# A change to a kernel

A Trainium2 kernel in Tile for eight cores. Each change is traced through the code before it is run; then its result is given, and at the end why.

## The reference

~~~python
import jax, jax.numpy as jnp
from jax import lax
import numpy as np
D_MODEL = 2048
BATCH = 1
SEQ = 256
DEPTH = 1
CONF_WIDTH = D_MODEL // 2
CONF_KERNEL = 31
SCONV_WIDTH = D_MODEL // 2
SCONV_KERNEL = 3
HEAD_DIM = 64
N_Q_HEADS = (D_MODEL // 2) // HEAD_DIM
N_KV_HEADS = 4
Q_WIDTH = N_Q_HEADS * HEAD_DIM
KV_WIDTH = N_KV_HEADS * HEAD_DIM
WINDOW = 128
BLOCK = 128
N_BRANCH = 3
D_FF = 4 * D_MODEL
RMS_EPS = 1e-6
LN_EPS = 1e-5
IN_SPLITS = (CONF_WIDTH, CONF_WIDTH,
             SCONV_WIDTH, SCONV_WIDTH, SCONV_WIDTH,
             Q_WIDTH, KV_WIDTH, KV_WIDTH,
             N_BRANCH * D_MODEL)
IN_WIDTH = sum(IN_SPLITS)
kernel_name = "hybrid_conformer_shortconv_swa_sink_block"
def rmsnorm(x, g):
    xf = x.astype(jnp.float32)
    y = xf * lax.rsqrt(jnp.mean(xf * xf, axis=-1, keepdims=True) + RMS_EPS)
    return y.astype(x.dtype) * g
def layernorm(x, g, b):
    xf = x.astype(jnp.float32)
    mu = jnp.mean(xf, axis=-1, keepdims=True)
    var = jnp.mean(jnp.square(xf - mu), axis=-1, keepdims=True)
    y = (xf - mu) * lax.rsqrt(var + LN_EPS)
    return y.astype(x.dtype) * g + b
def causal_depthwise_conv(x, w):
    k, c = w.shape
    return lax.conv_general_dilated(
        x, w[:, None, :].astype(x.dtype), window_strides=(1,),
        padding=((k - 1, 0),), dimension_numbers=("NWC", "WIO", "NWC"),
        feature_group_count=c)
def split_columns(u):
    outs, start = [], 0
    for width in IN_SPLITS:
        outs.append(u[..., start:start + width])
        start += width
    return outs
def sliding_window_sink_attention(q, k, v, sinks):
    b, s, _ = q.shape
    nb = s // BLOCK
    grp = N_Q_HEADS // N_KV_HEADS
    qb = q.reshape(b, nb, BLOCK, N_KV_HEADS, grp, HEAD_DIM)
    def band(t):
        t = t.reshape(b, s, N_KV_HEADS, HEAD_DIM)
        prev = jnp.pad(t, ((0, 0), (BLOCK, 0), (0, 0), (0, 0)))[:, :s]
        prev = prev.reshape(b, nb, BLOCK, N_KV_HEADS, HEAD_DIM)
        cur = t.reshape(b, nb, BLOCK, N_KV_HEADS, HEAD_DIM)
        return jnp.concatenate([prev, cur], axis=2)
    kb, vb = band(k), band(v)
    scores = jnp.einsum("bnqhgd,bnkhd->bnhgqk", qb, kb,
                        preferred_element_type=jnp.float32) * (HEAD_DIM ** -0.5)
    blk = jnp.arange(nb)
    qpos = blk[:, None, None] * BLOCK + jnp.arange(BLOCK)[None, :, None]
    kpos = (blk[:, None, None] - 1) * BLOCK + jnp.arange(2 * BLOCK)[None, None, :]
    diff = qpos - kpos
    valid = (diff >= 0) & (diff < WINDOW) & (kpos >= 0)
    scores = jnp.where(valid[None, :, None, None], scores, -jnp.inf)
    sink = sinks.astype(jnp.float32).reshape(1, 1, N_KV_HEADS, grp, 1, 1)
    m = jnp.maximum(jnp.max(scores, axis=-1, keepdims=True), sink)
    p = jnp.exp(scores - m)
    denom = jnp.sum(p, axis=-1, keepdims=True) + jnp.exp(sink - m)
    probs = (p / denom).astype(v.dtype)
    out = jnp.einsum("bnhgqk,bnkhd->bnqhgd", probs, vb)
    return out.reshape(b, s, Q_WIDTH)
def setup_float32(seed: int = 0) -> dict:
    key = jax.random.key(0)
    ks = jax.random.split(key, 20)
    f32 = jnp.float32
    def nrm(k, shape, scale):
        return jax.random.normal(k, shape, f32) * scale
    return {
        "x": nrm(ks[0], (BATCH, SEQ, D_MODEL), 1.0),
        "norm_mix_g": 1.0 + nrm(ks[1], (DEPTH, D_MODEL), 0.02),
        "w_in": nrm(ks[2], (DEPTH, D_MODEL, IN_WIDTH), D_MODEL ** -0.5),
        "gate_b": nrm(ks[3], (DEPTH, N_BRANCH, D_MODEL), 0.02),
        "conf_dw": nrm(ks[4], (DEPTH, CONF_KERNEL, CONF_WIDTH), CONF_KERNEL ** -0.5),
        "conf_ln_g": 1.0 + nrm(ks[5], (DEPTH, CONF_WIDTH), 0.02),
        "conf_ln_b": nrm(ks[6], (DEPTH, CONF_WIDTH), 0.02),
        "w_conf_out": nrm(ks[7], (DEPTH, CONF_WIDTH, D_MODEL), CONF_WIDTH ** -0.5),
        "sconv_w": nrm(ks[8], (DEPTH, SCONV_KERNEL, SCONV_WIDTH), SCONV_KERNEL ** -0.5),
        "w_sconv_out": nrm(ks[9], (DEPTH, SCONV_WIDTH, D_MODEL), SCONV_WIDTH ** -0.5),
        "sinks": nrm(ks[10], (DEPTH, N_Q_HEADS), 0.5),
        "w_attn_out": nrm(ks[11], (DEPTH, Q_WIDTH, D_MODEL), Q_WIDTH ** -0.5),
        "w_mix_out": nrm(ks[12], (DEPTH, D_MODEL, D_MODEL), D_MODEL ** -0.5),
        "norm_ffn_g": 1.0 + nrm(ks[13], (DEPTH, D_MODEL), 0.02),
        "w_up": nrm(ks[14], (DEPTH, D_MODEL, D_FF), D_MODEL ** -0.5),
        "w_down": nrm(ks[15], (DEPTH, D_FF, D_MODEL), D_FF ** -0.5),
        "final_g": 1.0 + nrm(ks[16], (D_MODEL,), 0.02),
    }
def reference_float32(x, norm_mix_g, w_in, gate_b, conf_dw, conf_ln_g, conf_ln_b, w_conf_out,
              sconv_w, w_sconv_out, sinks, w_attn_out, w_mix_out, norm_ffn_g,
              w_up, w_down, final_g):
    b, s, d = x.shape
    for l in range(DEPTH):
        h = rmsnorm(x, norm_mix_g[l])
        u = h @ w_in[l]
        a_val, a_gate, b_gate, c_gate, b_h, q, k, v, g = split_columns(u)
        a = a_val * jax.nn.sigmoid(a_gate)
        a = causal_depthwise_conv(a, conf_dw[l])
        a = jax.nn.silu(layernorm(a, conf_ln_g[l], conf_ln_b[l]))
        y_a = a @ w_conf_out[l]
        sc = causal_depthwise_conv(c_gate * b_h, sconv_w[l])
        y_b = (b_gate * sc) @ w_sconv_out[l]
        y_c = sliding_window_sink_attention(q, k, v, sinks[l]) @ w_attn_out[l]
        gates = jax.nn.sigmoid(g.reshape(b, s, N_BRANCH, d) + gate_b[l])
        merged = gates[:, :, 0] * y_a + gates[:, :, 1] * y_b + gates[:, :, 2] * y_c
        x = x + merged @ w_mix_out[l]
        h = rmsnorm(x, norm_ffn_g[l])
        x = x + jnp.square(jax.nn.relu(h @ w_up[l])) @ w_down[l]
    return rmsnorm(x, final_g)
_drawn_inputs = setup_float32
def setup_float32(seed=0):
    import zlib
    import numpy as np
    out = dict(_drawn_inputs(seed))
    spreads = {}
    factors = {'norm_mix_g': 2.852,
     'gate_b': 8.0,
     'conf_ln_g': 60.392,
     'conf_ln_b': 64.0,
     'sinks': 64.0,
     'norm_ffn_g': 11.644,
     'final_g': 8.469}
    for name, (base, spread) in spreads.items():
        noise = np.random.default_rng([zlib.crc32(name.encode()), seed]).standard_normal(out[name].shape)
        drawn = base * np.exp(spread * noise) if base else spread * noise
        out[name] = __import__('jax').numpy.asarray(drawn.astype(out[name].dtype))
    for name, factor in factors.items():
        out[name] = (out[name] * factor).astype(out[name].dtype)
    return out
def setup_inputs():
    return {k: jnp.asarray(v).astype(jnp.bfloat16) for k, v in setup_float32(0).items()}
def reference(**inputs):
    out = reference_float32(**{k: v.astype(jnp.float32) for k, v in inputs.items()})
    return jax.tree.map(lambda v: v.astype(jnp.bfloat16), out)
~~~

## The kernel

This version passes the check below. Lines that stand in the diff are not repeated here, as marked.

~~~python
from concourse import mybir
import concourse.bass as bass
from concourse.libnrt import PhysicalAddress, get_dma_mask_from_physical, logical_to_physical_core_id
C8 = ("core_a", "core_b", "hbm")
D8 = ("hbm", "core_a", "core_b")
G = [list(range(8))]
BF = mybir.dt.bfloat16
F32 = mybir.dt.float32
I32 = mybir.dt.int32
AF = mybir.ActivationFunctionType
OP = mybir.AluOpType
AX = mybir.AxisListType
ET = mybir.EngineType
BLK = [4 * (r % 2) + r // 2 for r in range(8)]
def input_shard_spec():
    chan = (None, None, C8)
    dcol = (None, None, D8)
    return {
        "x": (None, None, "hbm"), "norm_mix_g": (None, "hbm"), "w_in": (None, "hbm", None),
# ... lines 20 to 26 stand in the diff
    return logical_to_physical_core_id(log % 128, arm.node_id_4)
def kernel(tc, ins, outs):
    with tc.sbuf_pool(name="w", bufs=1) as P, tc.psum_pool(name="ps", bufs=1) as PS:
        with tc.manual_schedule(engines={ET.PE, ET.Activation, ET.DVE, ET.SP, ET.Pool}):
            _body(tc, tc.nc, ins, outs, P, PS)
def _body(tc, nc, ins, outs, P, PS):
    def T(shape, dt, name, tag=None):
        return P.tile(shape, dt, name=name, tag=tag or name, bufs=1)
    def ps(shape, tag, dt=F32, name=None):
        return PS.tile(shape, dt, name=name or tag, tag=tag, bufs={"u": 4, "a": 2, "b": 2}[tag])
    V, S, E = nc.vector, nc.scalar, nc.tensor
    SYNC = mybir.DependencyInfo(mybir.DependencyClass.Sync, mybir.DependencyReason.DATA)
    recent = []
    def after(inst, other):
        tc.add_manual_dep(inst.ins, other.ins.name, SYNC, reason="load pacing")
    def load(dst, src, gate=None, depth=3):
        i = nc.sync.dma_start(dst, src)
        if len(recent) >= depth:
            after(i, recent[-depth])
        if gate is not None:
            after(i, gate)
        recent.append(i)
# ... lines 49 to 58 stand in the diff
    ident = T([128, 128], BF, "ident")
    V.tensor_copy(ident[:], identf[:])
    eps = T([128, 1], F32, "eps")
    V.memset(eps[:], 1e-6)
    wrm = T([128, 1], F32, "wrm")
    S.activation(wrm[:], eps[:], AF.Sqrt)
    ones8 = T([128, 128], F32, "ones8")
    V.memset(ones8[:], 1.0)
    apad = T([128, 30 + 256], BF, "apad")
    V.memset(apad[:, 0:30], 0.0)
    cpad = T([128, 258], BF, "cpad")
    V.memset(cpad[:, 0:2], 0.0)
    pq_ = nc.sync.partition_id() & 6
    def narrow(name, base):
        t = T([128, 8, 256], BF, name)
# ... lines 74 to 89 stand in the diff
    snk = T([128, 2], BF, "snk")
    nc.sync.dma_start(snk[:], ins["sinks"][:, :].broadcast_to((128, 2)))
# ... lines 92 to 103 stand in the diff
            load(wo[:, i, 4 * j:4 * j + 4], w[0, 512 * j:512 * j + 512].rearrange("(k p) c -> p k c", p=128))
    wm = T([128, 16, 256], BF, "wm")
    for i in range(4):
        load(wm[:, 4 * i:4 * i + 4], ins["w_mix_out"][0, 512 * i:512 * i + 512].rearrange("(k p) c -> p k c", p=128))
    xo = T([128, 2, 256], BF, "xo")
    load(xo[:], ins["x"][0, :, bass.ds(pq_ * 128, 256)].rearrange("(t p) c -> p t c", p=128))
    wu = T([128, 16, 1024], BF, "wu")
    for f in range(4):
# ... lines 112 to 131 stand in the diff
            s = next(sems)
            inc = cc.remote_dma_broadcast_einops(dst, src, remote_sem=s, **kw)
            cc.wait_inc(s, inc, acquire=[dst])
# ... lines 135 to 141 stand in the diff
                dst = _peer(arm, r ^ 1)
# ... lines 143 to 167 stand in the diff
        S.activation(junk[:], xt[:, 0], AF.Square, accum_out=ssp[:, 0:1])
        V.scalar_tensor_tensor(junk2[:], xt[:, 1], 1.0, xt[:, 1], OP.mult, OP.mult, accum_out=ssp[:, 1:2])
        swap([(ssr[:], ssp[:])])
        nx = iter(range(NX))
        def pair_mm(w, rhs, lo=None):
            p = ps([128, 2, 256], "u")
            for h in range(2):
                for k in range(8):
                    l = w[:, k, 128 * h:128 * h + 128] if lo is None else w[:, k, 256 * h + lo:256 * h + lo + 128]
                    E.matmul(p[:, h], l, rhs[:, k], start=k == 0, stop=k == 7)
            i = next(nx)
            S.copy(snd[:, i], p[:, bass.ds(1 - apar, 1)].rearrange("p o c -> p (o c)"))
            return p[:, bass.ds(vpar, 1)].rearrange("p o c -> p (o c)"), i
        def swapi(*pp):
            swap([(rcv[:, i], snd[:, i]) for _, i in pp])
        def pair_sum(out, pp):
# ... lines 184 to 189 stand in the diff
        S.activation(wrm[:], eps[:], AF.Tanh)
        V.reciprocal(rs[:], rs[:])
        dg = T([128, 2, 128], F32, "dg")
        for t in range(2):
            V.tensor_scalar(dg[:, t], identf[:], rs[:, t:t + 1], None, OP.mult)
        pvl = pair_mm(wval, hT)
        swapi(pvl)
        prs = ps([128, 256], "b")
# ... lines 198 to 216 stand in the diff
        ik = next(nx)
        S.copy(snd[:, ik], pk_[:])
        swapi(pq, (None, ik))
        mask = T([128, 3, 128], BF, "mask")
        nc.gpsimd.memset(mask[:], 0.0)
        for j in (0, 2):
            nc.gpsimd.affine_select(out=mask[:, j], in_=mask[:, j], compare_op=OP.is_ge, fill=-1e30, base=0, pattern=[[-1, 128]], channel_multiplier=1)
        nc.gpsimd.affine_select(out=mask[:, 1], in_=mask[:, 1], compare_op=OP.is_gt, fill=-1e30, base=0, pattern=[[1, 128]], channel_multiplier=-1)
        tg = T([128, 256], F32, "tg")
        ug = T([128, 256], F32, "ug")
        uv = T([128, 256], F32, "uv")
        pair_sum(ug[:], pg)
        V.tensor_tensor(ug[:], ug[:], rsb[:], OP.mult)
        S.activation(tg[:], ug[:], AF.Tanh, scale=0.5)
        hN = T([128, 8, 256], BF, "hN")
        for j in range(2):
            V.tensor_tensor(hN[:, 4 * j:4 * j + 4], hT[:, 4 * j:4 * j + 4], rsb[:].unsqueeze(1).broadcast_to((128, 4, 256)), OP.mult)
        pair_sum(uv[:], pvl)
        V.tensor_tensor(uv[:], uv[:], rsb[:], OP.mult)
        V.scalar_tensor_tensor(apad[:, 30:], tg[:], 1.0, uv[:], OP.add, OP.mult)
        uq = T([128, 256], F32, "uq")
        qT = T([128, 256], BF, "qT")
        pair_sum(uq[:], pq)
        V.tensor_tensor(qT[:], uq[:], rsb[:], OP.mult)
        uk = T([128, 256], F32, "uk", tag="uq2")
# ... lines 242 to 255 stand in the diff
        V.tensor_scalar(nsnk[:], snk4[:].rearrange("p a b -> p (a b)"), -1.0, None, OP.mult)
        csb = T([128, 256], F32, "csb", tag="uv")
        hsb = T([128, 256], F32, "hsb", tag="uq2")
        bsb = T([128, 256], F32, "bsb")
        pcc = pair_mm(wc, hN)
        pkd = ps([128, 256], "a")
        E.matmul(pkd[:], idd[:], kv[0:64, :], start=True, stop=True)
        kd = T([128, 256], BF, "kd")
        V.tensor_copy(kd[:], pkd[:])
        vs = T([128, 2, 64], BF, "vs")
        pvt = ps([128, 2, 64], "a", BF)
        for j in range(2):
            E.transpose(pvt[:, j], kv[64:128, 128 * j:128 * j + 128], ident[64:128, 64:128])
        S.copy(vs[:], pvt[:])
        ph = pair_mm(wh, hN)
        swapi(pcc, ph)
        sc = []
        for h in range(2):
            hs = slice(64 * h, 64 * h + 64)
            s_ = ps([128, 384], "b")
            E.matmul(s_[:], ident[:], mask[:].rearrange("p a b -> p (a b)"), start=True, stop=False)
            E.matmul(s_[:, 0:128], qT[hs, 0:128], kd[hs, 0:128], start=False, stop=False)
            E.matmul(s_[:, 128:384], qT[hs, 128:256], kd[hs, :], start=False, stop=True)
            sc.append(s_)
        rm = T([128, 4], F32, "rm")
        nm = T([128, 4], F32, "nm")
        es = T([128, 4], F32, "es")
        l = T([128, 4], F32, "l")
        pr_ = T([128, 2, 384], BF, "pr_")
        pn = T([128, 2, 384], BF, "pn")
        HB = [(h, b, lo, hi) for h in range(2) for b, (lo, hi) in enumerate(((0, 128), (128, 384)))]
        for h, b, lo, hi in HB:
            V.tensor_reduce(rm[:, 2 * h + b:2 * h + b + 1], sc[h][:, lo:hi], AX.X, OP.max)
        V.scalar_tensor_tensor(nm[:], rm[:], -0.125, nsnk[:], OP.mult, OP.min)
        V.tensor_tensor(es[:], snk4[:].rearrange("p a b -> p (a b)"), nm[:], OP.add)
        for h, b, lo, hi in HB:
            i = 2 * h + b
            S.activation(pr_[:, h, lo:hi], sc[h][:, lo:hi], AF.Exp, bias=nm[:, i:i + 1], scale=0.125, accum_out=l[:, i:i + 1])
        S.activation(es[:], es[:], AF.Exp)
        pb = pair_mm(wb, hN)
        swapi(pb)
        pair_sum(csb[:], pcc)
        pair_sum(hsb[:], ph)
        V.tensor_tensor(cpad[:, 2:], csb[:], hsb[:], OP.mult)
        V.tensor_tensor(l[:], l[:], es[:], OP.add)
        V.reciprocal(l[:], l[:])
        for h, b, lo, hi in HB:
            i = 2 * h + b
            V.tensor_scalar(pn[:, h, lo:hi], pr_[:, h, lo:hi], l[:, i:i + 1], None, OP.mult)
        pc = ps([128, 256], "b")
        for i in range(31):
            E.matmul(pc[:], dgl[i], apad[:, i:i + 256], start=i == 0, stop=i == 30)
        av = T([128, 512], F32, "av")
        S.copy(av[:, 0:256], pc[:])
        S.activation(av[:, 256:512], pc[:], AF.Square)
        pT = T([128, 6, 128], BF, "pT")
        pp = ps([128, 6, 128], "a", BF)
        for j in range(6):
            E.transpose(pp[:, j], pn[:, j // 3, 128 * (j % 3):128 * (j % 3) + 128], ident[:])
        V.tensor_copy(pT[:], pp[:])
        pair_sum(bsb[:], pb)
        psc = ps([128, 256], "b")
        for i in range(3):
            E.matmul(psc[:], dgs[:, i], cpad[:, i:i + 256], start=i == 0, stop=i == 2)
        sco = T([128, 256], BF, "sco")
        V.tensor_tensor(sco[:], bsb[:], psc[:], OP.mult)
        pst = ps([128, 4], "a")
        for i in range(4):
            E.matmul(pst[:, i:i + 1], av[:, 128 * i:128 * i + 128], ones8[:, 0:1], start=True, stop=True)
        st = T([128, 4], F32, "st")
        V.tensor_copy(st[:], pst[:])
        po = ps([128, 256], "a")
        for h in range(2):
            hs = slice(64 * h, 64 * h + 64)
            E.matmul(po[hs, 0:128], vs[:, 0], pT[:, 3 * h], start=True, stop=True)
            E.matmul(po[hs, 128:256], vs[:, 0], pT[:, 3 * h + 1], start=True, stop=False)
            E.matmul(po[hs, 128:256], vs[:, 1], pT[:, 3 * h + 2], start=False, stop=True)
# ... lines 333 to 349 stand in the diff
        V.tensor_scalar(tot[:], tot[:], 1.0 / 1024, None, OP.mult)
        va = T([128, 2], F32, "va")
        V.tensor_tensor(va[:], tot[:, 0:2], tot[:, 0:2], OP.mult)
        V.tensor_tensor(va[:], tot[:, 2:4], va[:], OP.subtract)
        V.tensor_scalar(va[:], va[:], 0.0, 1e-5, OP.max, OP.add)
        ry = T([128, 2], F32, "ry")
        rt = T([128, 2], F32, "rt")
        vh = T([128, 2], F32, "vh")
        V.tensor_scalar(ry[:].bitcast(I32), va[:].bitcast(I32), 1, None, OP.logical_shift_right)
        V.tensor_scalar(vh[:], va[:], -0.5, None, OP.mult)
        V.tensor_scalar(ry[:].bitcast(I32), ry[:].bitcast(I32), -1.0, float(0x5f3759df), OP.mult, OP.add)
        for _ in range(3):
            V.tensor_tensor(rt[:], ry[:], ry[:], OP.mult)
            V.tensor_tensor(rt[:], rt[:], vh[:], OP.mult)
            V.scalar_tensor_tensor(ry[:], rt[:], 1.5, ry[:], OP.add, OP.mult)
        V.scalar_tensor_tensor(rt[:], tot[:, 0:2], -1.0, ry[:], OP.mult, OP.mult)
        dl = T([128, 2, 2, 128], F32, "dl", tag="rl")
        for t in range(2):
            V.tensor_scalar(dl[:, 0, t], identf[:], ry[:, t:t + 1], None, OP.mult)
            V.tensor_scalar(dl[:, 1, t], identf[:], rt[:, t:t + 1], None, OP.mult)
        gate_fin(2, g2)
        g1 = gate_mm(1)
        pS = ps([128, 512], "b")
        E.matmul(pS[:], ones8[:], dl[:].rearrange("p a b c -> p (a b c)"), start=True, stop=True)
# ... lines 374 to 384 stand in the diff
        S.activation(wrm[:], eps[:], AF.Sqrt)
        ident2 = T([128, 128], BF, "ident2")
        V.tensor_scalar(ident2[:], identf[:], 2.0, None, OP.mult)
        acc = T([128, 3, 2, 128], F32, "acc", tag="hN")
        for t in range(2):
# ... lines 390 to 396 stand in the diff
                V.scalar_tensor_tensor(acc[:, b], gt[:, b, :, ts], 1.0, py[:], OP.add, OP.mult)
                if b == 1:
                    V.tensor_tensor(acc[:, 2], acc[:, 2], acc[:, 1], OP.add)
                if b == 0:
                    V.tensor_tensor(m[:], acc[:, 2], acc[:, 0], OP.add)
            ag(mg[t][:], m[:].rearrange("p a b -> p (a b)"))
# ... lines 403 to 438 stand in the diff
                for o in range(2):
                    f = 2 * f2 + o
# ... lines 441 to 506 stand in the diff
~~~

## The check

Each version is built for the chip and then run in the instruction-level simulator with its race detector on. The run must end, and the outputs must be finite and agree with the reference within bounds. A version can fail by a data race, a semaphore race, a deadlock, NaN or inf, wrong values, a read of memory that it has not written, or a refusal by the build. The simulator fills memory that was never written with NaN and refuses most reads of bytes that still belong to an earlier tile. Tile gives a tile its slot at its first write; tiles of one tag take their slots in the order in which the code first writes them, while other ready work may be reordered; a deadlock over slots is found when the kernel is built.

## Change 1, to the kernel above

~~~diff
--- before.py
+++ after.py
@@ -20,7 +20,7 @@
         "gate_b": dcol, "conf_dw": chan, "sconv_w": chan,
         "conf_ln_g": (None, C8), "conf_ln_b": (None, C8),
         "w_conf_out": dcol, "w_sconv_out": dcol, "w_attn_out": dcol, "w_mix_out": dcol,
-        "w_up": chan, "w_down": (None, C8, None), "sinks": (None, C8), "norm_ffn_g": (None, D8),
+        "w_up": chan, "w_down": dcol, "final_g": (D8,), "sinks": (None, C8), "norm_ffn_g": (None, D8),
     }
 def _peer(arm, rank):
     log = arm.logical - arm.logical % 8 + rank
@@ -49,10 +49,10 @@
         return i
     w_in = ins["w_in"][0]
     xt = T([128, 2, 1024], BF, "xt")
-    for t in range(2):
-        S.dma_start(xt[:, t], ins["x"][0, 128 * t:128 * t + 128])
+    nc.sync.dma_start(xt[:, 0], ins["x"][0, 0:128])
+    S.dma_start(xt[:, 1], ins["x"][0, 128:256])
     rowsA = T([8, 128], BF, "rowsA")
-    nc.sync.dma_start(rowsA[:], ins["norm_mix_g"][0].rearrange("(k p) -> k p", p=128))
+    S.dma_start(rowsA[:], ins["norm_mix_g"][0].rearrange("(k p) -> k p", p=128))
     identf = T([128, 128], F32, "identf")
     nc.gpsimd.memset(identf[:], 0.0)
     nc.gpsimd.affine_select(out=identf[:], in_=identf[:], compare_op=OP.not_equal, fill=1.0, base=0, pattern=[[-1, 128]], channel_multiplier=1)
@@ -74,16 +74,17 @@
         for i in range(2):
             load(t[:, 4 * i:4 * i + 4], w_in[512 * i:512 * i + 512, bass.ds(pq_ * 128 + base, 256)].rearrange("(k p) c -> p k c", p=128))
         return t
-    rowsB = T([44, 128], BF, "rowsB")
+    rowsB = T([13, 128], BF, "rowsB")
+    rowsC = T([31, 128], BF, "rowsC")
+    S.dma_start(rowsC[:], ins["conf_dw"][0])
     wgate = narrow("wgate", 1024)
-    nc.sync.dma_start(rowsB[0:31, :], ins["conf_dw"][0])
     wval = narrow("wval", 0)
-    nc.sync.dma_start(rowsB[31:34, :], ins["sconv_w"][0])
-    nc.sync.dma_start(rowsB[34:40, :], ins["gate_b"][0].rearrange("b (o p) -> (b o) p", p=128))
-    nc.sync.dma_start(rowsB[40:41, :], ins["conf_ln_g"][:, :])
+    nc.sync.dma_start(rowsB[0:3, :], ins["sconv_w"][0])
+    nc.sync.dma_start(rowsB[3:9, :], ins["gate_b"][0].rearrange("b (o p) -> (b o) p", p=128))
+    nc.sync.dma_start(rowsB[9:10, :], ins["conf_ln_g"][:, :])
     wq = narrow("wq", 5120)
-    nc.sync.dma_start(rowsB[41:42, :], ins["conf_ln_b"][:, :])
-    nc.sync.dma_start(rowsB[42:44, :], ins["norm_ffn_g"][0].rearrange("(k p) -> k p", p=128))
+    nc.sync.dma_start(rowsB[10:11, :], ins["conf_ln_b"][:, :])
+    nc.sync.dma_start(rowsB[11:13, :], ins["norm_ffn_g"][0].rearrange("(k p) -> k p", p=128))
     wkv = T([128, 8, 128], BF, "wkv")
     for i, base in enumerate((6144, 6400)):
         load(wkv[:, :, 64 * i:64 * i + 64], w_in[:, bass.ds(pq_ * 32 + base, 64)].rearrange("(k p) c -> p k c", p=128))
@@ -92,12 +93,14 @@
     wc = narrow("wc", 3072)
     wh = narrow("wh", 4096)
     wb = narrow("wb", 2048)
-    wg = T([128, 3, 8, 512], BF, "wg")
+    big = T([128, 18432], BF, "big")
+    wg = big[:, 0:12288].rearrange("p (b k c) -> p b k c", b=3, k=8)
+    wo = big[:, 12288:18432].rearrange("p (b k c) -> p b k c", b=3, k=8)
+    hida = [[big[:, 2048 * (4 * t + f):2048 * (4 * t + f) + 2048].rearrange("p (r c) -> p r c", r=8) for f in range(4)] for t in range(2)]
     for i in (2, 1, 0):
         for h in range(2):
             for j in range(2):
                 load(wg[:, i, 4 * j:4 * j + 4, 256 * h:256 * h + 256], w_in[512 * j:512 * j + 512, bass.ds(pq_ * 128 + 6656 + 2048 * i + 1024 * h, 256)].rearrange("(k p) c -> p k c", p=128))
-    wo = T([128, 3, 8, 256], BF, "wo")
     for i in (2, 1, 0):
         w = ins[("w_conf_out", "w_sconv_out", "w_attn_out")[i]]
         for j in range(2):
@@ -112,20 +115,19 @@
         for i in range(4):
             load(wu[:, 4 * i:4 * i + 4, 256 * f:256 * f + 256], ins["w_up"][0, 512 * i:512 * i + 512, 256 * f:256 * f + 256].rearrange("(k p) c -> p k c", p=128))
     fg = T([128, 256], BF, "fg")
-    for r in range(8):
-        nc.sync.dma_start(fg[16 * r:16 * r + 16, :], ins["final_g"][256 * BLK[r]:256 * BLK[r] + 256].rearrange("(o c) -> o c", o=1).broadcast_to((16, 256)))
+    nc.sync.dma_start(fg[:], ins["final_g"].ap().rearrange("(o c) -> o c", o=1).broadcast_to((128, 256)))
     st_all = T([128, 8, 4], F32, "st_all")
-    e1 = [T([128, 8, 256], BF, f"e1_{i}") for i in range(3)]
+    e1t = [T([128, 2064], BF, f"e1_{i}") for i in range(3)]
+    e1 = [a[:, 0:2048].rearrange("p (r c) -> p r c", r=8) for a in e1t]
+    yo = [a[:].rearrange("p (r c) -> p r c", r=8) for a in e1t]
     mg = [T([128, 8, 256], BF, f"mg{i}") for i in range(2)]
     h2 = [T([128, 8, 256], BF, f"h2{i}") for i in range(2)]
-    x2r = T([128, 512], BF, "x2r")
-    zr = [e1[i][:].rearrange("p a b -> p (a b)") for i in range(2)]
-    yo = mg
+    s2a = T([128, 8, 2], F32, "s2a")
     ssr = T([128, 2], F32, "ssr")
     NX = 13
     snd = T([128, NX, 256], BF, "snd")
     rcv = T([128, NX, 256], BF, "rcv")
-    shared = [st_all[:]] + [a[:] for a in e1 + mg + h2 + [x2r, ssr, rcv]]
+    shared = [st_all[:], big[:]] + [a[:] for a in e1t + mg + h2 + [s2a, ssr, rcv]]
     with tc.collective(replica_groups=G, shared_outs=shared, sems=40) as cc:
         sems = iter(cc.sems)
         def bc(dst, src, **kw):
@@ -135,7 +137,7 @@
         def ag(dst, src):
             bc(dst, src, repeat="R p f -> S p R f")
         def swap(pairs):
-            ss_ = [next(sems) for _ in pairs]
+            sem = next(sems)
             n = 0
             for arm in tc.SwitchCoreId([ET.Pool]):
                 r = arm.logical % 8
@@ -143,25 +145,28 @@
                 pa = PhysicalAddress.from_phys(dst)
                 mask = get_dma_mask_from_physical(_peer(arm, r), dst)
                 n = bin(mask).count("1")
-                for (d, s_), sem in zip(pairs, ss_):
+                for d, s_ in pairs:
                     cc.remote_dma(d, s_, remote_sem=sem, pid=pa.pnc, routing_id=arm.pa.rid, dma_engine_mask=mask)
-            for (d, s_), sem in zip(pairs, ss_):
-                cc.wait_inc(sem, n, acquire=[d])
+            cc.wait_inc(sem, n * len(pairs), acquire=[d for d, _ in pairs])
         vpar = nc.vector.partition_id() & 1
         apar = nc.scalar.partition_id() & 1
-        pr = ps([128, 8], "b", BF)
+        wps = ps([128, 128], "u", BF)
+        for _ in range(22):
+            E.transpose(wps[:], ident[:], ident[:])
+        pr = ps([128, 8], "u", BF)
         E.transpose(pr[:], rowsA[:], ident[0:8, 0:8])
         pva = T([128, 8], F32, "pva")
         V.tensor_copy(pva[:], pr[:])
         hT = T([128, 8, 256], BF, "hT")
         for t in range(2):
             ts = slice(128 * t, 128 * t + 128)
-            p = ps([128, 8, 128], "a", BF)
+            p = ps([128, 5, 128], "a", BF)
+            p3 = ps([128, 3, 128], "b", BF)
             for k in range(8):
-                E.transpose(p[:, k], xt[:, t, 128 * k:128 * k + 128], ident[:])
-            V.tensor_tensor(hT[:, 0:5, ts], p[:, 0:5], pva[:, 0:5].unsqueeze(2).broadcast_to((128, 5, 128)), OP.mult)
+                E.transpose(p[:, k] if k < 5 else p3[:, k - 5], xt[:, t, 128 * k:128 * k + 128], ident[:])
+            V.tensor_tensor(hT[:, 0:5, ts], p[:], pva[:, 0:5].unsqueeze(2).broadcast_to((128, 5, 128)), OP.mult)
             for k in range(5, 8):
-                S.activation(hT[:, k, ts], p[:, k], AF.Copy, scale=pva[:, k:k + 1])
+                S.activation(hT[:, k, ts], p3[:, k - 5], AF.Copy, scale=pva[:, k:k + 1])
         junk = T([128, 1024], BF, "junk")
         junk2 = T([128, 1024], BF, "junk2")
         ssp = T([128, 2], F32, "ssp")
@@ -184,6 +189,10 @@
             V.tensor_tensor(out, pp[0], rcv[:, pp[1]], OP.add)
         pg = pair_mm(wgate, hT)
         swapi(pg)
+        prc = ps([128, 31], "b", BF)
+        E.transpose(prc[:], rowsC[:], ident[0:31, 0:31])
+        cwh = T([128, 31], F32, "cwh")
+        V.tensor_scalar(cwh[:], prc[:], 0.5, None, OP.mult)
         rs = T([128, 2], F32, "rs")
         V.tensor_tensor(rs[:], ssp[:], ssr[:], OP.add)
         S.activation(rs[:], rs[:], AF.Sqrt, scale=1.0 / 2048, bias=eps[:])
@@ -198,19 +207,19 @@
         E.matmul(prs[:], ones8[:], dg[:].rearrange("p a b -> p (a b)"), start=True, stop=True)
         rsb = T([128, 256], F32, "rsb")
         S.copy(rsb[:], prs[:])
-        pr = ps([128, 44], "b", BF)
-        E.transpose(pr[:], rowsB[:], ident[0:44, 0:44])
-        pv = T([128, 44], F32, "pv")
-        pvh = T([128, 44], F32, "pvh")
-        V.tensor_copy(pv[:], pr[:])
-        V.tensor_scalar(pvh[:], pv[:], 0.5, None, OP.mult)
         dgc = T([128, 16, 128], BF, "dgc")
         dgc2 = T([128, 16, 128], BF, "dgc2")
         dgl = [dgc[:, i] if i < 16 else dgc2[:, i - 16] for i in range(31)]
+        for i in range(8):
+            V.tensor_scalar(dgl[i], ident[:], cwh[:, i:1 + i], None, OP.mult)
+        pr = ps([128, 13], "b", BF)
+        pv = T([128, 13], F32, "pv")
+        pvh = T([128, 13], F32, "pvh")
         idd = T([64, 128], BF, "idd")
         nc.gpsimd.tensor_copy(idd[:, 0:64], identf[0:64, 0:64])
         nc.gpsimd.tensor_copy(idd[:, 64:128], identf[0:64, 0:64])
         pq = pair_mm(wq, hT)
+        E.transpose(pr[:], rowsB[:], ident[0:13, 0:13])
         pk_ = ps([128, 256], "u")
         for k in range(8):
             E.matmul(pk_[:], wkv[:, k], hT[:, k], start=k == 0, stop=k == 7)
@@ -242,14 +251,16 @@
         kv = T([128, 256], BF, "kv")
         V.tensor_tensor(uk[:], pk_[:], rcv[:, ik], OP.add)
         V.tensor_tensor(kv[:], uk[:], rsb[:], OP.mult)
-        for i in range(31):
+        V.tensor_copy(pv[:], pr[:])
+        V.tensor_scalar(pvh[:], pv[:], 0.5, None, OP.mult)
+        for i in range(8, 31):
             if i % 2:
-                V.tensor_scalar(dgl[i], ident[:], pvh[:, i:1 + i], None, OP.mult)
+                V.tensor_scalar(dgl[i], ident[:], cwh[:, i:1 + i], None, OP.mult)
             else:
-                S.activation(dgl[i], ident[:], AF.Copy, scale=pvh[:, i:1 + i])
+                S.activation(dgl[i], ident[:], AF.Copy, scale=cwh[:, i:1 + i])
         dgs = T([128, 3, 128], BF, "dgs")
         for i in range(3):
-            V.tensor_scalar(dgs[:, i], ident[:], pv[:, 31 + i:32 + i], None, OP.mult)
+            V.tensor_scalar(dgs[:, i], ident[:], pv[:, i:1 + i], None, OP.mult)
         snk4 = T([128, 2, 2], F32, "snk4")
         V.tensor_copy(snk4[:], snk[:].unsqueeze(2).broadcast_to((128, 2, 2)))
         nsnk = T([128, 4], F32, "nsnk")
@@ -333,17 +344,19 @@
         oT = T([128, 256], BF, "oT")
         V.tensor_copy(oT[:], po[:])
         ag(st_all[:], st[:])
-        ag(e1[1][:], sco[:])
-        ag(e1[2][:], oT[:])
+        ag(e1[1], sco[:])
+        ag(e1[2], oT[:])
         gt = T([128, 3, 2, 256], BF, "gt")
         def gate_mm(b):
-            pp = [pair_mm(wg[:, b], hN, 128 * o) for o in range(2)]
-            swapi(*pp)
+            pp = []
+            for o in range(2):
+                pp.append(pair_mm(wg[:, b], hN, 128 * o))
+                swapi(pp[-1])
             return pp
         def gate_fin(b, pp):
             for o in range(2):
                 pair_sum(ug[:], pp[o])
-                S.activation(gt[:, b, o], ug[:], AF.Tanh, scale=0.5, bias=pvh[:, 34 + 2 * b + o:35 + 2 * b + o])
+                S.activation(gt[:, b, o], ug[:], AF.Tanh, scale=0.5, bias=pvh[:, 3 + 2 * b + o:4 + 2 * b + o])
         g2 = gate_mm(2)
         tot = T([128, 4], F32, "tot")
         V.tensor_reduce(tot[:], st_all[:].rearrange("p r f -> p f r"), AX.X, OP.add)
@@ -374,11 +387,11 @@
         mu = T([128, 256], F32, "mu")
         V.tensor_tensor(mu[:], av[:, 0:256], pS[:, 0:256], OP.mult)
         V.tensor_tensor(mu[:], mu[:], pS[:, 256:512], OP.add)
-        S.activation(tg[:], mu[:], AF.Tanh, scale=pvh[:, 40:41], bias=pvh[:, 41:42])
-        V.tensor_scalar(mu[:], mu[:], pvh[:, 40:41], pvh[:, 41:42], OP.mult, OP.add)
+        S.activation(tg[:], mu[:], AF.Tanh, scale=pvh[:, 9:10], bias=pvh[:, 10:11])
+        V.tensor_scalar(mu[:], mu[:], pvh[:, 9:10], pvh[:, 10:11], OP.mult, OP.add)
         asl = T([128, 256], BF, "asl")
         V.scalar_tensor_tensor(asl[:], tg[:], 1.0, mu[:], OP.add, OP.mult)
-        ag(e1[0][:], asl[:])
+        ag(e1[0], asl[:])
         gate_fin(1, g1)
         g0 = gate_mm(0)
         gate_fin(0, g0)
@@ -390,7 +403,7 @@
             ts = slice(128 * t, 128 * t + 128)
             m = T([128, 2, 128], BF, f"m{t}")
             for b in (2, 1, 0):
-                py = ps([128, 2, 128], "u")
+                py = ps([128, 2, 128], "ab"[b % 2])
                 for o in range(2):
                     for k in range(8):
                         E.matmul(py[:, o], wo[:, b, k, 128 * o:128 * o + 128], e1[b][:, k, ts], start=k == 0, stop=k == 7)
@@ -403,36 +416,24 @@
         x2t = T([128, 2, 256], BF, "x2t")
         xcs = []
         for t in range(2):
-            pm = ps([128, 2, 128], "u")
             hg = T([128, 2, 128], BF, f"hg{t}")
+            xc = T([128, 2, 128], BF, f"xc{t}")
+            pms = []
             for o in range(2):
-                E.matmul(pm[:, o], xo[:, t, 128 * o:128 * o + 128], ident2[:], start=True, stop=False)
+                pm = ps([128, 128], "u")
+                E.matmul(pm[:], xo[:, t, 128 * o:128 * o + 128], ident2[:], start=True, stop=False)
                 for k in range(16):
-                    E.matmul(pm[:, o], wm[:, 2 * BLK[k // 2] + k % 2, 128 * o:128 * o + 128], mg[t][:, k // 2, 128 * (k % 2):128 * (k % 2) + 128], start=False, stop=k == 15)
-                V.tensor_scalar(hg[:, o], pm[:, o], pvh[:, 42 + o:43 + o], None, OP.mult)
+                    E.matmul(pm[:], wm[:, 2 * BLK[k // 2] + k % 2, 128 * o:128 * o + 128], mg[t][:, k // 2, 128 * (k % 2):128 * (k % 2) + 128], start=False, stop=k == 15)
+                V.tensor_scalar(hg[:, o], pm[:], pvh[:, 11 + o:12 + o], None, OP.mult)
+                pms.append(pm)
             ag(h2[t][:], hg[:].rearrange("p a b -> p (a b)"))
-            xc = T([128, 2, 128], BF, f"xc{t}")
-            S.activation(xc[:], pm[:], AF.Copy, scale=0.5)
+            for o in range(2):
+                S.activation(xc[:, o], pms[o][:], AF.Copy, scale=0.5)
             xcs.append(xc)
-        for t in range(2):
-            p = ps([128, 2, 128], "a", BF)
-            for o in range(2):
-                E.transpose(p[:, o], xcs[t][:, o], ident[:])
-            V.tensor_copy(x2t[:, t], p[:].rearrange("p a b -> p (a b)"))
-        bc(x2r[:], x2t[:].rearrange("p a b -> p (a b)"), rearrange="R (S p) f -> S (R p) f")
-        blkf = T([128, 8, 16], F32, "blkf")
-        V.tensor_reduce(blkf[:, 0], identf[:].rearrange("p (c t) -> p t c", t=16), AX.X, OP.add)
-        for i in range(1, 8):
-            V.tensor_copy(blkf[:, i], blkf[:, 0])
-        sel = T([128, 8, 128], BF, "sel")
-        V.memset(sel[:], 0.0)
-        for cb in range(8):
-            V.tensor_copy(sel[:, cb, 16 * cb:16 * cb + 16], blkf[:, 0])
-        blk = blkf[:].rearrange("p a b -> p (a b)")
-        hid = [T([128, 8, 128], BF, f"hid{t}", tag=["junk", "junk2"][t]) for t in range(2)]
         rl = T([128, 2, 2, 128], F32, "rl")
+        hid = [T([128, 2, 128], BF, f"hid{i}") for i in range(2)]
         jk = T([128, 256], BF, "jk")
-        rs2 = []
+        s2p = T([128, 2], F32, "s2p")
         for t in range(2):
             for f2 in range(4):
                 pu = ps([128, 2, 128], "u")
@@ -441,66 +442,54 @@
                     for k in range(16):
                         E.matmul(pu[:, o], wu[:, 2 * BLK[k // 2] + k % 2, 128 * f:128 * f + 128], h2[t][:, k // 2, 128 * (k % 2):128 * (k % 2) + 128], start=k == 0, stop=k == 15)
                 S.activation(rl[:, f2 % 2], pu[:], AF.Relu)
-                V.scalar_tensor_tensor(hid[t][:, 2 * f2:2 * f2 + 2], pu[:], 0.0, rl[:, f2 % 2], OP.max, OP.mult)
-                if t == 0 and f2 == 3:
+                hh = hid[f2 % 2]
+                V.scalar_tensor_tensor(hh[:], pu[:], 0.0, rl[:, f2 % 2], OP.max, OP.mult)
+                ag(hida[t][f2], hh[:].rearrange("p a b -> p (a b)"))
+                if t == 0 and f2 == 0:
                     for t2 in range(2):
-                        s2 = T([128, 1], F32, f"s2{t2}")
-                        S.activation(jk[:], x2r[:, 256 * t2:256 * t2 + 256], AF.Square, accum_out=s2[:])
-                        p = ps([128, 1], "b")
-                        E.matmul(p[:], blk, s2[:], start=True, stop=True)
-                        r = T([128, 1], F32, f"rs2{t2}")
-                        V.tensor_scalar(r[:], p[:], 1.0 / 2048, 1e-6, OP.mult, OP.add)
-                        V.reciprocal(r[:], r[:])
-                        rs2.append(r)
-        zts = [T([128, 2048], BF, f"zts{t}", tag=["xt", "hT"][t]) for t in range(2)]
-        wd = []
-        for i in range(8):
-            w = T([128, 2048], BF, f"wd{i}", tag=["wgate", "wval", "wq", "wc", "wh", "wb", "dgc", "dgc2"][i])
-            load(w[:], ins["w_down"][0, 128 * i:128 * i + 128])
-            wd.append(w)
-        def down(t, n):
-            pd = ps([128, 512], "u")
-            for f in range(8):
-                E.matmul(pd[:], hid[t][:, f], wd[f][:, 512 * n:512 * n + 512], start=f == 0, stop=f == 7)
-            z = zts[t][:, 512 * n:512 * n + 512]
-            V.tensor_copy(z[:, 0:256], pd[:, 0:256])
-            S.copy(z[:, 256:512], pd[:, 256:512])
-            bc(zr[t][:, 512 * n:512 * n + 512], z, rearrange="R (S p) f -> S (R p) f")
-        def red(pz, t, n):
-            for cb in (2 * n, 2 * n + 1):
-                E.matmul(pz[:], sel[:, BLK.index(cb)], zr[t][:, 256 * cb:256 * cb + 256], start=cb == 0, stop=cb == 7)
-        def fin(pz, t):
+                        p = ps([128, 2, 128], "a", BF)
+                        for o in range(2):
+                            E.transpose(p[:, o], xcs[t2][:, o], ident[:])
+                        V.tensor_copy(x2t[:, t2], p[:].rearrange("p a b -> p (a b)"))
+                        S.activation(jk[:], x2t[:, t2], AF.Square, accum_out=s2p[:, t2:t2 + 1])
+                if t == 0 and f2 == 1:
+                    ag(s2a[:], s2p[:])
+        rs2 = T([128, 2], F32, "rs2")
+        V.tensor_reduce(rs2[:], s2a[:].rearrange("p r f -> p f r"), AX.X, OP.add)
+        V.tensor_scalar(rs2[:], rs2[:], 1.0 / 2048, 1e-6, OP.mult, OP.add)
+        V.reciprocal(rs2[:], rs2[:])
+        wd = [[None, None] for _ in range(4)]
+        wdv = ins["w_down"][0].rearrange("(r f p) c -> p f r c", f=8, p=128)
+        tags = iter(["wgate", "wval", "wq", "wc", "wh", "wb", "dgc", "dgc2"])
+        for f2 in range(4):
+            for o in range(2):
+                w = T([128, 8, 256], BF, f"wd{f2}{o}", tag=next(tags))
+                for j in range(2):
+                    load(w[:, 4 * j:4 * j + 4], wdv[:, 2 * f2 + o, 4 * j:4 * j + 4])
+                wd[f2][o] = w
+        for t in range(2):
+            pz = ps([128, 256], "b")
+            for f2 in range(4):
+                for r in range(8):
+                    for o in range(2):
+                        E.matmul(pz[:], hida[t][f2][:, r, 128 * o:128 * o + 128], wd[f2][o][:, r], start=f2 + r + o == 0, stop=f2 == 3 and r == 7 and o == 1)
             x3 = T([128, 256], F32, f"x3{t}", tag=["ug", "tg"][t])
-            V.scalar_tensor_tensor(x3[:], pz[:], rs2[t][:], x2r[:, 256 * t:256 * t + 256], OP.mult, OP.add)
-            s3 = T([128, 1], F32, f"s3{t}")
-            S.activation(jk[:], x3[:], AF.Square, accum_out=s3[:])
-            p = ps([128, 1], "b")
-            E.matmul(p[:], blk, s3[:], start=True, stop=True)
-            r = T([128, 1], F32, f"r3{t}")
-            S.activation(r[:], p[:], AF.Sqrt, scale=1.0 / 2048, bias=eps[:])
-            V.reciprocal(r[:], r[:])
-            y = T([128, 256], BF, f"y{t}")
-            V.scalar_tensor_tensor(y[:], x3[:], r[:], fg[:], OP.mult, OP.mult)
-            ag(yo[t][:], y[:])
-        def store(t):
-            for r in range(8):
-                (nc.sync if r % 2 or t == 0 else S).dma_start(
-                    out=outs[0][0, 128 * t:128 * t + 128, 256 * BLK[r]:256 * BLK[r] + 256].rearrange("(r t) c -> t r c", t=16),
-                    in_=yo[t][16 * r:16 * r + 16])
-        pz0 = ps([128, 256], "b")
-        pz1 = ps([128, 256], "a")
-        for n in range(4):
-            down(0, n)
-        down(1, 0)
-        for n in range(4):
-            red(pz0, 0, n)
-        down(1, 1)
-        fin(pz0, 0)
-        down(1, 2)
-        red(pz1, 1, 0)
-        down(1, 3)
-        for n in range(1, 4):
-            red(pz1, 1, n)
-        fin(pz1, 1)
-        store(0)
-    store(1)
+            V.scalar_tensor_tensor(x3[:], pz[:], rs2[:, t:t + 1], x2t[:, t], OP.mult, OP.add)
+            yp = T([128, 129], F32, f"yp{t}")
+            S.activation(jk[:], x3[:], AF.Square, accum_out=yp[:, 128:129])
+            V.tensor_tensor(yp[:, 0:128].bitcast(BF), x3[:], fg[:], OP.mult)
+            ag(yo[t], yp[:].bitcast(BF))
+            r3 = T([128, 1], F32, f"r3{t}")
+            V.tensor_reduce(r3[:], yo[t][:, :, 256:258].bitcast(F32).rearrange("p r f -> p f r"), AX.X, OP.add)
+            S.activation(r3[:], r3[:], AF.Sqrt, scale=1.0 / 2048, bias=eps[:])
+            V.reciprocal(r3[:], r3[:])
+            ot = T([128, 2048], BF, f"ot{t}", tag=["xt", "hT"][t])
+            for h in range(2):
+                o_ = ot[:, 1024 * h:1024 * h + 1024].rearrange("p (a f) -> p a f", a=4)
+                i_ = yo[t][:, h::2, 0:256]
+                if h == 0:
+                    V.tensor_scalar(o_, i_, r3[:], None, OP.mult)
+                else:
+                    S.activation(o_, i_, AF.Copy, scale=r3[:])
+            for h in range(2):
+                (nc.sync if h == 0 else S).dma_start(out=outs[0][0, 128 * t:128 * t + 128, 1024 * h:1024 * h + 1024], in_=ot[:, 1024 * h:1024 * h + 1024])
~~~

### Trace

1. The hunks in order:
 - Shard spec: `w_down` becomes `dcol` and `final_g` is sharded by `D8`.
 - `xt` and `rowsA` loads are spread over the SP and ACT queues.
 - `rowsB` shrinks to 13 rows, and `rowsC` of 31 rows is added.
 - `big` of 18432 bf16 carries `wg`, `wo` and the gather targets `hida`.
 - `fg` becomes one load. `e1t` of 2064 carries `e1` and `yo`; `s2a` is new, and `big` joins `shared`.
 - `swap` uses one semaphore for all its pairs.
 - There are 22 warm-up transposes; `pr` moves to tag "u", and `p` is split into `p` ("a") and `p3` ("b").
 - `prc`/`cwh` are new; the `pv`/`pvh` indices shift and the `dgl` build is split.
 - `gate_mm` swaps per half. `py` moves to "a"/"b", and `pm` is one tile per half.
 - The FFN tail gathers `hid` and multiplies by column-sharded `w_down`. The final norm runs over gathered `yo`, and stores come from `ot`.

2. Sharding of the FFN. `BLK = [4 * (r % 2) + r // 2 ...]` is the D8 block of rank r; under C8 the block is r. `w_up` is C8, so rank r holds hidden columns 1024r on, and `hida[t][f2][:, r, 128*o:...]` is hidden row 1024r + 128(2·f2+o) + p. `wdv` splits rows as `(r f p)` with f=8, p=128, and `w` holds `wdv[:, 2 * f2 + o, r]`, the same row. First trip (0,0,0): row p on both sides. Middle (f2=2, r=3, o=1): 3072+640+p on both. Last (3,7,1): 7168+896+p on both. The output is tokens by the core's own 256 D8 columns, which is what `x2t[:, t]` and `fg` hold. Indices agree.

3. `pv` columns: sconv 0..2 (`pv[:, i:1 + i]`), gates 3+2b+o up to 8, norm gain 9, bias 10, FFN gain 11 and 12. Rows of `rowsB` are loaded at 0:3, 3:9, 9:10, 10:11, 11:13, so all 13 are written before the transpose. `cwh` is 0.5 times the 31 convolution rows, as `pvh` was. They agree.

4. Odd transpose widths: 31 and 13 bf16 columns. The Trainium skill's PSUM page says a 2-byte transpose writes pairs as words and a last slot without a partner is paired with zero. The extra half-word lies after the tile's last element in its own padded bank, where nothing else lives. Reads of bf16 from PSUM at element alignment are legal. Closed.

5. Do the PSUM slots cycle? The engines are under `manual_schedule`.
 - Tag "u" (4): wps, pr, pg, pvl, then pq takes wps (no reader), pk_ takes pr (read by `V.tensor_copy(pva...)`), pcc takes pg, ph takes pvl, pb takes pq. Gates 2 take pk_ and pcc, gates 1 take ph and pb, gates 0 reuse gates 2 after `gate_fin(2, g2)`. Four pm follow, then eight pu; the xc copies precede the first pu.
 - Tag "b" (2): p3, p3, prc, prs, pr, s0, s1, pc, psc, pS, py1, py1, pz, pz. The second score tile takes pr's slot, and `V.tensor_copy(pv[:], pr[:])` stands earlier.
 - Tag "a": p, p, pkd, pvt, pp, pst, po, four py, two p.
 Every slot's last reader stands earlier in the code than its next writer, so no cycle appears.

6. Semaphores. `swap` takes one each: ssr, pg, pvl, pq+pk, pcc+ph, pb, and six for gates, 12. Gathers: st_all, three e1, two mg, two h2, eight hida, s2a, two yo, 19. The total is 31 of 40. Can `cc.wait_inc(sem, n * len(pairs), ...)` pass early? For pcc and ph it waits 2n, the sum of both transfers, and no partial wait exists on that semaphore. The DMA page's hazard is a wait for a partial count; this waits for the full sum. Closed.

7. Can a peer write `hida` while a core still reads `wg` or `wo`? `hida[t][f]` starts at 2048(4t+f). [0][0] to [1][1] cover 0..12287, all inside `wg`; [1][2] and [1][3] cover 12288..16383, inside `wo`. A sender computes t=0 hidden after all `h2[0]` arrive. Each peer's `h2[0]` follows its `mg[0]`, which needs `gt` for all three gates, so every `wg` read is finished. The t=1 pieces follow all `h2[1]`, which follow each peer's `m1`, made from the last `py` reading `wo`. The semaphores carry that chain. Ordered.

8. Does `yo` overwrite `e1` too early? `yo[0]` uses `e1t[0]`. Its sender runs `pz` after the t=1 `pu` matmuls on PE, which need every peer's `h2[1]`, hence every peer's last `e1` read. Ordered.

9. Source reuse: `hh = hid[f2 % 2]` is rewritten at f2=2 while the f2=0 send may still read it. The wait on arrivals, `acquire=[dst]`, does not prove that the core's own send has finished reading. The printed call passes `src` to `remote_dma_broadcast_einops`, and Tile tracks WAR through the tile's access history, so the V write has a tracked earlier reader. That closes it as far as the lines show; how the helper records that read is not printed, so some risk stays.

10. `big` is loaded before the collective and listed in `shared`. The loads on SP wait on nothing of the collective in the printed lines, so an entry that waits for them cannot cycle. The reads of `wg` come before any `hida` acquire, by code order. No fault shows.

11. The `yp` packing. `yp` is 129 fp32, viewed as 258 bf16; the sum of squares occupies columns 256:258, byte 512, and 516-byte rows keep fp32 alignment. V writes 0:128 as bf16 and ACT writes column 128 before the gather. A low half of the sum may look like a bf16 NaN, but it is only moved as bytes and read back through `.bitcast(F32)`. `yo[t][:, h::2, 0:256]` takes ranks 0,2,4,6 (blocks 0..3) and then 1,3,5,7 (blocks 4..7), matching the two 1024-column stores.

12. Numbers and operands. `rs2` is 1/(mean+eps), the squared scale that relu² needs, from eight partial sums in `s2a`. `pz` has one start (f2+r+o==0) and one stop. Each V instruction has at most one PSUM tensor input: `x3` reads `pz`, with `x2t` and `rs2` in SBUF. `ot` is 4096 bytes, the size of `xt` and `hT`. `wd` is 4096 bytes in tags of 4096.

13. Space: `big` is 36864 bytes, equal to `wg` 24576 plus `wo` 12288. `sel`, `blkf` and `x2r` go (3584 bytes); `hid`, `rowsC`, `s2a`, `cwh` and the 96 bytes of `e1t` add under 2 KiB. The total falls.

14. Weighing: no certain fault remains. The riskiest access is the remote `hida` write over weights, closed by the wait on all `h2[t]`, which each core sends only after its own gate and `wo` reads. Lesser doubts are the reuse of `hid` as a send source and the `.ap()` call on `final_g`, whose handle type is not printed. The forecast is a pass.

Verdict before the run: it passes the check (chance of passing: 75 in 100).

### Result

The version produced NaN or inf.

~~~text
concourse.bass_interp.WorkerFailure: Worker process crashed during simulation: 6 (exit code 1), 8 (exit code 1)
Worker 6 raised bass_rust.NonfiniteError: yp0_8587 has 1 nan elements, 0.0030281007751937986%
(The other workers' errors are in this exception's `raised`, and on stderr.)
~~~

## Trying a fix

Step 11 saw the bit pattern and wrongly dismissed it. Worker 6 reports 1 NaN in yp0_8587 as 0.0030281%, which is 1 in 33024 = 128 × 258, so `yp` was judged as 258 bf16 columns; worker 8's message is not shown. `accum_out=yp[:, 128:129]` stores an fp32 sum of squares, and `ag(yo[t], yp[:].bitcast(BF))` reads its two halves as bf16. The low half is mantissa bits: where bits 14 to 7 are all ones it reads as NaN or inf, though the sum is finite. A repair must send only elements finite in the type of the send. Splitting the sum into a bf16 head and remainder does that, and needs no retyped view of the remote destination. The send for `t` = 1 has the same slip; the loop line mends both.

~~~diff
--- before.py
+++ after.py
@@ -476,10 +476,14 @@
             x3 = T([128, 256], F32, f"x3{t}", tag=["ug", "tg"][t])
             V.scalar_tensor_tensor(x3[:], pz[:], rs2[:, t:t + 1], x2t[:, t], OP.mult, OP.add)
-            yp = T([128, 129], F32, f"yp{t}")
-            S.activation(jk[:], x3[:], AF.Square, accum_out=yp[:, 128:129])
-            V.tensor_tensor(yp[:, 0:128].bitcast(BF), x3[:], fg[:], OP.mult)
-            ag(yo[t], yp[:].bitcast(BF))
+            yp = T([128, 258], BF, f"yp{t}")
+            s3 = T([128, 2], F32, f"s3{t}")
+            S.activation(jk[:], x3[:], AF.Square, accum_out=s3[:, 0:1])
+            V.tensor_tensor(yp[:, 0:256], x3[:], fg[:], OP.mult)
+            V.tensor_copy(yp[:, 256:257], s3[:, 0:1])
+            V.tensor_tensor(yp[:, 257:258], s3[:, 0:1], yp[:, 256:257], OP.subtract)
+            ag(yo[t], yp[:])
             r3 = T([128, 1], F32, f"r3{t}")
-            V.tensor_reduce(r3[:], yo[t][:, :, 256:258].bitcast(F32).rearrange("p r f -> p f r"), AX.X, OP.add)
+            V.tensor_reduce(s3[:], yo[t][:, :, 256:258].rearrange("p r f -> p f r"), AX.X, OP.add)
+            V.tensor_tensor(r3[:], s3[:, 0:1], s3[:, 1:2], OP.add)
             S.activation(r3[:], r3[:], AF.Sqrt, scale=1.0 / 2048, bias=eps[:])
             V.reciprocal(r3[:], r3[:])
~~~

Every sent column is now a finite bf16 value. Head plus remainder keeps about 16 bits of each partial sum, and the reduction and the add run in fp32, so the norm hardly moves. `yp` stays 516 bytes per partition, and `s3` adds two small tiles. The gather shape and semaphore count stay the same. The remaining risk is a fault that the NaN hid in the last gathers, in the reuse of `hid`, or in the stores. Chance of passing: 86 in 100.

The patched version passed the check.

The run confirms that finite head and remainder columns let the gathers and stores pass; the patched version was not run on a chip. The old bytes would move intact on a chip and be read back as fp32, so the patch quiets the check more than it cures a fault. It gives up the exact fp32 partial sum for about 16 bits, and adds three V instructions per `t`. Typing both ends of the gather as fp32 would keep the sum exact.

## Why change 1 failed

The rule that decides comes from the message: the simulator tests values for finiteness in the dtype of the access. Before the change the lines were safe because `ag(yo[t][:], y[:])` sent only bf16 values, and `s3` stayed in fp32 tiles of its own.

On a chip a same-dtype DMA is a plain copy (the Trainium skill's DMA page lists memcpy as the default), so only the checker objects.

The trace in hindsight. Step 11 went wrong. It wrote that "A low half of the sum may look like a bf16 NaN, but it is only moved as bytes and read back through `.bitcast(F32)`". It found the exact bits and then assumed, without any line to support it, that the finiteness check ignores a transfer. The eight exponent bits of a low half are all ones in about 1 value in 256. With 128 sums of `yp0` on each of eight cores, 1024 in all, about four hits are expected, so a hit on some core was near certain.

Step 9 closed the reuse of `hid[f2 % 2]` on Tile's tracking of the source read. The patched version keeps that reuse unchanged and passed, so it was no fault for the checker. The same holds for `.ap()` on `final_g`. The recount of step 6, 12 swaps and 19 gathers making 31 semaphores, stands.

To carry over. When a change packs an fp32 value into a bf16 buffer and sends both as bf16, ask whether the value's low half can read as NaN in that view; this simulator rejects it there. Send elements that are finite in the dtype of the access: a bf16 head and remainder, at some cost in precision, or an fp32 view, whose words are finite if each upper half is.
